# A change to a kernel

A Trainium2 kernel in Tile. Each change is traced through the code before it is run; then its result is given, and at the end why.

## The inputs

From the reference program:

~~~python
D_MODEL = 1024
BATCH = 1
SEQ = 512
DEPTH = 2
HEAD_DIM = 64
RET_HEADS = 8
DIL_HEADS = 8
SB_HEADS = D_MODEL // HEAD_DIM
RET_WIDTH = RET_HEADS * HEAD_DIM
DIL_WIDTH = DIL_HEADS * HEAD_DIM
SB_WIDTH = SB_HEADS * HEAD_DIM
HYB_IN = 4 * RET_WIDTH + 3 * DIL_WIDTH
D_FF = 2816
BLOCK = 128
RET_CHUNK = 128
RET_ROPE_THETA = 10000.0
ROPE_THETA = 500000.0
ROPE_DIM = HEAD_DIM // 4
DILATED_PATTERNS = ((128, 1), (512, 4), (2048, 16))
NORM_EPS = 1e-6
GN_EPS = 1e-5
N_EVEN = (DEPTH + 1) // 2
N_ODD = DEPTH // 2
kernel_name = "hybrid_retention_dilated_stickbreaking_macaron"
_drawn_inputs = setup_inputs
def setup_inputs(seed: int = 0) -> dict:
    key = jax.random.key(seed)
    ks = jax.random.split(key, 16)
    f32 = jnp.float32
    def gain(k, shape):
        return 1.0 + 0.02 * jax.random.normal(k, shape, f32)
    def dense(k, shape, fan_in):
        return jax.random.normal(k, shape, f32) * (fan_in ** -0.5)
    return {
        'x': jax.random.normal(ks[0], (BATCH, SEQ, D_MODEL), f32),
        'ffn1_norm': gain(ks[1], (DEPTH, D_MODEL)),
        'ffn1_w_in': dense(ks[2], (DEPTH, D_MODEL, 2 * D_FF), D_MODEL),
        'ffn1_w_out': dense(ks[3], (DEPTH, D_FF, D_MODEL), D_FF),
        'mix_norm': gain(ks[4], (DEPTH, D_MODEL)),
        'ffn2_norm': gain(ks[5], (DEPTH, D_MODEL)),
        'ffn2_w_in': dense(ks[6], (DEPTH, D_MODEL, 2 * D_FF), D_MODEL),
        'ffn2_w_out': dense(ks[7], (DEPTH, D_FF, D_MODEL), D_FF),
        'hyb_w_in': dense(ks[8], (N_EVEN, D_MODEL, HYB_IN), D_MODEL),
        'ret_gn': gain(ks[9], (N_EVEN, RET_WIDTH)),
        'hyb_w_out': dense(ks[10], (N_EVEN, RET_WIDTH + DIL_WIDTH, D_MODEL), RET_WIDTH + DIL_WIDTH),
        'sb_w_in': dense(ks[11], (N_ODD, D_MODEL, 3 * SB_WIDTH), D_MODEL),
        'sb_w_out': dense(ks[12], (N_ODD, SB_WIDTH, D_MODEL), SB_WIDTH),
        'final_norm': gain(ks[13], (D_MODEL,)),
    }
def setup_inputs(seed=0):
    import zlib
    import numpy as np
    out = dict(_drawn_inputs(seed))
    spreads = {}
    factors = {'ffn1_norm': 4.032, 'ffn2_norm': 5.363, 'ret_gn': 25.967, 'final_norm': 7.548}
    for name, (base, spread) in spreads.items():
        noise = np.random.default_rng([zlib.crc32(name.encode()), seed]).standard_normal(out[name].shape)
        drawn = base * np.exp(spread * noise) if base else spread * noise
        out[name] = __import__('jax').numpy.asarray(drawn.astype(out[name].dtype))
    for name, factor in factors.items():
        out[name] = (out[name] * factor).astype(out[name].dtype)
    return out
~~~

## The kernel

This version passes the check below.

~~~python
from contextlib import ExitStack
import numpy as np
import concourse.bass as bass
import concourse.tile as tile
from concourse import mybir
from concourse._compat import with_exitstack
F32 = mybir.dt.float32
F32R = mybir.dt.float32r
AF = mybir.ActivationFunctionType
ALU = mybir.AluOpType
P = 128
SEQ = 512
D = 1024
DFF = 2816
KC = D // P
FC = DFF // P
NB = SEQ // P
DH = 64
NEG = -1.0e30
NORM_EPS = 1e-6
GN_EPS = 1e-5
@with_exitstack
def trunk(ctx: ExitStack, tc: tile.TileContext, a: dict, out: bass.AP):
    nc = tc.nc
    cpool = ctx.enter_context(tc.tile_pool(name="cpool", bufs=1))
    wraw = ctx.enter_context(tc.tile_pool(name="wraw", bufs=3))
    whi = ctx.enter_context(tc.tile_pool(name="whi", bufs=3))
    wlo = ctx.enter_context(tc.tile_pool(name="wlo", bufs=3))
    hpool = ctx.enter_context(tc.tile_pool(name="hpool", bufs=1))
    big = ctx.enter_context(tc.tile_pool(name="big", bufs=22))
    tmp = ctx.enter_context(tc.tile_pool(name="tmp", bufs=12))
    psa = ctx.enter_context(tc.tile_pool(name="psa", bufs=4, space=bass.MemoryType.PSUM))
    pst = ctx.enter_context(tc.tile_pool(name="pst", bufs=4, space=bass.MemoryType.PSUM))
    count = [0]
    def nm(s):
        count[0] += 1
        return f"{s}_{count[0]}"
    def T(shape=(P, SEQ), dt=F32):
        return tmp.tile(list(shape), dt, tag="tmp", name=nm("tmp"))
    def B(shape, dt):
        return big.tile(list(shape), dt, tag="big", name=nm("big"))
    def ACC():
        return psa.tile([P, SEQ], F32, tag="acc", name=nm("acc"))
    def ATT():
        return pst.tile([P, SEQ], F32, tag="att", name=nm("att"))
    def f32(ap):
        return ap.bitcast(F32)
    act = {"set": None, "load": None, "used": []}
    nosync = mybir.DependencyInfo(mybir.DependencyClass.NoSync, mybir.DependencyReason.DATA)
    def act_set(name):
        if act["set"] == name:
            return
        ld = nc.scalar.preload_act_table_set(name)
        for i in act["used"]:
            tc.add_manual_dep(ld.ins, i.name, nosync, reason="table set order")
        act.update(set=name, load=ld.ins, used=[])
    def func(o, i, f, **kw):
        r = nc.scalar.activation(out=o, in_=i, func=f, **kw)
        tc.add_manual_dep(r.ins, act["load"].name, nosync, reason="table set order")
        act["used"].append(r.ins)
        return r
    LNEXP = "natural_log_exp_and_others"
    SILU = "silu_and_others"
    def const(name, cols, dt=F32):
        t = cpool.tile([P, cols], F32, tag=name, name=name)
        nc.sync.dma_start(t, a[name])
        return t
    def const_r(name, cols):
        t = cpool.tile([P, cols], F32R, tag=name, name=name)
        raw = T((P, cols))
        nc.sync.dma_start(raw, a[name])
        nc.vector.tensor_copy(t, raw)
        return t
    gains = const("gains", 60)
    x = []
    for c in range(KC):
        t = hpool.tile([P, SEQ], F32, tag=f"x{c}", name=f"x{c}")
        nc.sync.dma_start(t, a["xT"][c])
        x.append(t)
    ones_ms = const("ones_ms", P)
    bd = const("bd", P)
    ident = const("ident", P)
    ident_r = const_r("ident", P) if False else None
    eps_n = cpool.tile([P, 1], F32, tag="eps_n", name="eps_n")
    nc.vector.memset(eps_n, NORM_EPS)
    eps_g = cpool.tile([P, 1], F32, tag="eps_g", name="eps_g")
    nc.vector.memset(eps_g, GN_EPS)
    one = cpool.tile([P, 1], F32, tag="one", name="one")
    nc.vector.memset(one, 1.0)
    lo_turn = [0]
    def weight(src, cols):
        raw = wraw.tile([P, 1024], F32, tag="wraw", name=nm("wraw"))
        hi = whi.tile([P, 1024], F32R, tag="whi", name=nm("whi"))
        lo = wlo.tile([P, 1024], F32R, tag="wlo", name=nm("wlo"))
        nc.sync.dma_start(raw[:, :cols], src)
        nc.scalar.copy(out=hi[:, :cols], in_=raw[:, :cols])
        nc.gpsimd.tensor_tensor(out=lo[:, :cols], in0=raw[:, :cols], in1=f32(hi[:, :cols]), op=ALU.subtract)
        return hi, lo
    def mm3(ps, whl, col, rhs_hi, rhs_lo, first, last):
        h, l = whl
        nc.tensor.matmul(ps, h[:, col:col + P], rhs_hi, start=first, stop=False)
        nc.tensor.matmul(ps, h[:, col:col + P], rhs_lo, start=False, stop=False)
        nc.tensor.matmul(ps, l[:, col:col + P], rhs_hi, start=False, stop=last)
    def split(hi, lo, src):
        nc.scalar.copy(out=hi, in_=src)
        nc.vector.tensor_tensor(out=lo, in0=src, in1=f32(hi), op=ALU.subtract)
    hh = [hpool.tile([P, 2, SEQ], F32R, tag=f"h{c}", name=f"h{c}") for c in range(KC)]
    def rstd(ps, eps, eps_t):
        act_set(LNEXP)
        l = T()
        func(l, ps, AF.Ln, bias=eps_t)
        r0 = T()
        func(r0, l, AF.Exp, scale=-0.5)
        b = T()
        nc.vector.scalar_tensor_tensor(out=b, in0=ps, scalar=eps, in1=r0, op0=ALU.add, op1=ALU.mult)
        nc.vector.scalar_tensor_tensor(out=b, in0=b, scalar=-0.5, in1=r0, op0=ALU.mult, op1=ALU.mult)
        r = T()
        nc.vector.scalar_tensor_tensor(out=r, in0=b, scalar=1.5, in1=r0, op0=ALU.add, op1=ALU.mult)
        return r
    def norm_chunk(c, gcol, ss, want_h=True):
        g = gains[:, gcol + c:gcol + c + 1]
        if want_h:
            hi, lo = hh[c][:, 0, :], hh[c][:, 1, :]
            nc.scalar.activation(out=hi, in_=x[c], func=AF.Copy, scale=g)
            nc.vector.scalar_tensor_tensor(out=lo, in0=x[c], scalar=g, in1=f32(hi), op0=ALU.mult, op1=ALU.subtract)
        if c == 0:
            nc.scalar.activation(out=ss, in_=x[c], func=AF.Square)
        else:
            s = T()
            nc.scalar.activation(out=s, in_=x[c], func=AF.Square)
            nc.vector.tensor_add(out=ss, in0=ss, in1=s)
    def norm_r(ss):
        ps = ATT()
        nc.tensor.matmul(ps, ones_ms, ss, start=True, stop=True)
        return rstd(ps, NORM_EPS, eps_n)
    def norm_start():
        return hpool.tile([P, SEQ], F32, tag="ss", name=nm("ss"))
    rt = [hpool.tile([P, SEQ], F32, tag=f"r{i}", name=f"r{i}") for i in range(1)]
    def proj_tile(src, ps):
        w = weight(src, D)
        for k in range(KC):
            mm3(ps, w, k * P, hh[k][:, 0, :], hh[k][:, 1, :], k == 0, k == KC - 1)
    def out_proj(wsrc, n, chunks, scale, gcol, want_h=True):
        ss = norm_start()
        pieces = []
        left, at = n, 0
        while left:
            m = min(left, 8 if left % 7 or left > 14 else 7)
            pieces.append((at, m))
            at, left = at + m, left - m
        for d in range(KC):
            ps = ACC()
            for p0, m in pieces:
                w = weight(wsrc[d][:, p0 * P:(p0 + m) * P], m * P)
                for j in range(m):
                    f = p0 + j
                    mm3(ps, w, j * P, chunks[f][:, 0, :], chunks[f][:, 1, :], f == 0, f == n - 1)
            nc.vector.scalar_tensor_tensor(out=x[d], in0=ps, scalar=scale, in1=x[d], op0=ALU.mult, op1=ALU.add)
            norm_chunk(d, gcol, ss, want_h)
        return ss
    def ffn(ss, w_in, w_out, gcol_next, want_h=True):
        r = norm_r(ss)
        act_set(SILU)
        us = []
        for f in range(FC):
            pg, pu = ACC(), ACC()
            proj_tile(w_in[f], pg)
            t1 = T()
            nc.vector.tensor_mul(out=t1, in0=pg, in1=r)
            s = T()
            func(s, t1, AF.Silu)
            proj_tile(w_in[FC + f], pu)
            t2 = T()
            nc.vector.tensor_mul(out=t2, in0=pu, in1=r)
            nc.vector.tensor_mul(out=t2, in0=t2, in1=s)
            u = B((P, 2, SEQ), F32R)
            split(u[:, 0, :], u[:, 1, :], t2)
            us.append(u)
        return out_proj(w_out, FC, us, 0.5, gcol_next, want_h)
    def token_r(r):
        pt = ATT()
        for t in range(NB):
            nc.tensor.transpose(pt[:, t * P:(t + 1) * P], r[:, t * P:(t + 1) * P], ident)
        rtm = T((P, NB))
        nc.vector.tensor_copy(rtm, pt.rearrange("p (b c) -> p b c", c=P)[:, :, 0])
        return rtm
    def values(wsrc, rtm):
        pv = [ACC() for _ in range(NB)]
        for u in range(4):
            h, l = weight(wsrc[u], 1024)
            for kk in range(2):
                k = 2 * u + kk
                wh, wl = h[:, kk * 512:kk * 512 + 512], l[:, kk * 512:kk * 512 + 512]
                for t in range(NB):
                    hi, lo = hh[k][:, 0, t * P:(t + 1) * P], hh[k][:, 1, t * P:(t + 1) * P]
                    nc.tensor.matmul(pv[t], hi, wh, start=k == 0, stop=False)
                    nc.tensor.matmul(pv[t], hi, wl, start=False, stop=False)
                    nc.tensor.matmul(pv[t], lo, wh, start=False, stop=k == KC - 1)
        vs = []
        for t in range(NB):
            v = B((P, 8, 2, DH), F32R)
            src = pv[t].rearrange("p (h d) -> p h d", d=DH)
            rc = rtm[:, t:t + 1]
            nc.scalar.activation(out=v[:, :, 0, :], in_=src, func=AF.Copy, scale=rc)
            nc.vector.scalar_tensor_tensor(out=v[:, :, 1, :], in0=src, scalar=rc, in1=f32(v[:, :, 0, :]),
                                           op0=ALU.mult, op1=ALU.subtract)
            vs.append(v)
        return vs
    def qk3(ps, st, st_sl, mv, mv_sl, base, last=True):
        rows = slice(base, base + DH)
        nc.tensor.matmul(ps, st[rows, 0, st_sl], mv[rows, 0, mv_sl], start=True, stop=False)
        nc.tensor.matmul(ps, st[rows, 0, st_sl], mv[rows, 1, mv_sl], start=False, stop=False)
        nc.tensor.matmul(ps, st[rows, 1, st_sl], mv[rows, 0, mv_sl], start=False, stop=last)
    def pv_mm(po, v, hd, j, ahl, n, first, last):
        st = v[:, hd, :, :].rearrange("p a d -> p (a d)")
        nc.tensor.matmul(po[:, SEQ - n:], st, ahl[:, 0, :n], start=first, stop=False, skip_group_check=True)
        nc.tensor.matmul(po[:, SEQ - n:], st, ahl[:, 1, :n], start=False, stop=last, skip_group_check=True)
    def fold(o, po, base):
        t = T()
        oth = DH - base
        nc.scalar.copy(out=t[base:base + DH, :], in_=po[oth:oth + DH, :])
        nc.vector.tensor_add(out=o[base:base + DH, :], in0=po[base:base + DH, :], in1=t[base:base + DH, :])
    def qk_plain(src, rr):
        ps = ACC()
        proj_tile(src, ps)
        y = T()
        nc.vector.tensor_mul(out=y, in0=ps, in1=rr)
        q = B((P, 2, SEQ), F32R)
        split(q[:, 0, :], q[:, 1, :], y)
        return q
    def qk_rot(src, cs, mask):
        ps = ACC()
        proj_tile(src, ps)
        sh = T()
        nc.vector.stream_shuffle(sh, ps, mask)
        t1 = T()
        nc.vector.tensor_mul(out=t1, in0=ps, in1=cs[:, 0, :])
        nc.gpsimd.tensor_tensor(out=sh, in0=sh, in1=cs[:, 1, :], op=ALU.mult)
        nc.vector.tensor_add(out=t1, in0=t1, in1=sh)
        q = B((P, 2, SEQ), F32R)
        split(q[:, 0, :], q[:, 1, :], t1)
        return q
    def rot_tables(name, r):
        cs = B((P, 2, SEQ), F32)
        nc.sync.dma_start(cs.rearrange("p a t -> p (a t)"), a[name])
        for i in range(2):
            nc.gpsimd.tensor_tensor(out=cs[:, i, :], in0=cs[:, i, :], in1=r, op=ALU.mult)
        return cs
    def hybrid(ss, gcol_next):
        r = norm_r(ss)
        rtm = token_r(r)
        act_set(SILU)
        gates = []
        for p in range(4):
            ps = ACC()
            proj_tile(a["hyb_g"][p], ps)
            g = T()
            nc.vector.tensor_mul(out=g, in0=ps, in1=r)
            if p % 2 == 0:
                gg = B((P, 2, SEQ), F32)
            gates.append(gg[:, p % 2, :])
            func(gates[-1], g, AF.Silu)
        act_set(LNEXP)
        rv = values(a["hyb_rv"], rtm)
        rot_r = rot_tables("rot_ret", r)
        sw_r = [(i + 16) % 32 for i in range(32)]
        rot_d = rot_tables("rot_dil", r)
        sw_d = [i + 8 if i < 8 else i - 8 if i < 16 else i for i in range(32)]
        outs = []
        for p in range(4):
            q = qk_rot(a["hyb_rq"][p], rot_r, sw_r)
            k = qk_rot(a["hyb_rk"][p], rot_r, sw_r)
            dec = B((P, 2, SEQ), F32)
            nc.sync.dma_start(dec.rearrange("p a t -> p (a t)"), a["decay"][p])
            o = T()
            for e in range(2):
                po = ATT()
                for j in range(NB):
                    n = SEQ - j * P
                    ps = ATT()
                    qk3(ps[:, :n], k, slice(j * P, j * P + P), q, slice(j * P, SEQ), e * DH)
                    t = T()
                    nc.vector.tensor_mul(out=t[:, :n], in0=ps[:, :n], in1=dec[:, e, :n])
                    ah = B((P, 2, SEQ), F32R)
                    split(ah[:, 0, :n], ah[:, 1, :n], t[:, :n])
                    pv_mm(po, rv[j], 2 * p + e, j, ah, n, j == 0, j == NB - 1)
                fold(o, po, e * DH)
            mu = ATT()
            nc.tensor.matmul(mu, bd, o, start=True, stop=True)
            nc.vector.tensor_sub(out=o, in0=o, in1=mu)
            sq = T()
            nc.scalar.activation(out=sq, in_=o, func=AF.Square)
            var = ATT()
            nc.tensor.matmul(var, bd, sq, start=True, stop=True)
            rs = rstd(var, GN_EPS, eps_g)
            nc.vector.scalar_tensor_tensor(out=rs, in0=rs, scalar=gains[:, 56 + p:57 + p], in1=gates[p],
                                           op0=ALU.mult, op1=ALU.mult)
            nc.vector.tensor_mul(out=o, in0=o, in1=rs)
            oo = B((P, 2, SEQ), F32R)
            split(oo[:, 0, :], oo[:, 1, :], o)
            outs.append(oo)
        dv = values(a["hyb_dv"], rtm)
        dmask = B((P, SEQ), F32)
        nc.sync.dma_start(dmask, a["dmask"])
        for p in range(4):
            q = qk_rot(a["hyb_dq"][p], rot_d, sw_d)
            k = qk_rot(a["hyb_dk"][p], rot_d, sw_d)
            o = T()
            for e in range(2):
                pt = []
                pns = []
                for i in range(NB):
                    n = (i + 1) * P
                    ps = ATT()
                    qk3(ps[:, :n], q, slice(i * P, n), k, slice(0, n), e * DH)
                    s = T()
                    m = T((P, 1))
                    nc.vector.scalar_tensor_tensor(out=s[:, :n], in0=ps[:, :n], scalar=0.125,
                                                   in1=dmask[:, SEQ - n:], op0=ALU.mult, op1=ALU.add)
                    nc.vector.tensor_reduce(out=m, in_=s[:, :n], axis=mybir.AxisListType.X, op=ALU.max,
                                            negate=True)
                    den = T((P, 1))
                    func(s[:, :n], s[:, :n], AF.Exp, bias=m, accum_out=den)
                    rd = T((P, 1))
                    nc.vector.reciprocal(rd, den)
                    nc.gpsimd.tensor_scalar(s[:, :n], s[:, :n], rd, None, op0=ALU.mult)
                    pns.append(s)
                po = ATT()
                for j in range(NB):
                    n = SEQ - j * P
                    pt = ATT()
                    for i in range(j, NB):
                        nc.tensor.transpose(pt[:, (i - j) * P:(i - j + 1) * P], pns[i][:, j * P:j * P + P], ident)
                    ah = B((P, 2, SEQ), F32R)
                    split(ah[:, 0, :n], ah[:, 1, :n], pt[:, :n])
                    pv_mm(po, dv[j], 2 * p + e, j, ah, n, j == 0, j == NB - 1)
                fold(o, po, e * DH)
            oo = B((P, 2, SEQ), F32R)
            split(oo[:, 0, :], oo[:, 1, :], o)
            outs.append(oo)
        return out_proj(a["hyb_o"], 8, outs, 1.0, gcol_next)
    tri = const_r("tri", P)
    nones = const_r("nones", P)
    idr = const_r("ident", P) if False else cpool.tile([P, P], F32R, tag="idr", name="idr")
    nc.vector.tensor_copy(idr, ident)
    cmask = const_r("cmask", P)
    def stick(ss, gcol_next):
        r = norm_r(ss)
        rtm = token_r(r)
        r8 = hpool.tile([P, SEQ], F32, tag="r8", name="r8")
        nc.scalar.mul(out=r8, in_=r, mul=0.125)
        act_set(LNEXP)
        vs = [values(a["sb_v"][g], rtm) for g in range(2)]
        outs = []
        for p in range(8):
            q = qk_plain(a["sb_q"][p], r8)
            k = qk_plain(a["sb_k"][p], r)
            o = T()
            for e in range(2):
                sps = {}
                zs = {}
                po = ACC()
                for j in reversed(range(NB)):
                    n = SEQ - j * P
                    z = ATT()
                    zs[j] = z
                    qk3(z[:, :n], k, slice(j * P, j * P + P), q, slice(j * P, SEQ), e * DH, last=False)
                    nc.tensor.matmul(z[:, :P], idr, cmask, start=False, stop=True)
                    t = T()
                    nc.scalar.activation(out=t[:, :n], in_=z[:, :n], func=AF.Abs)
                    func(t[:, :n], t[:, :n], AF.Exp, scale=-1.0)
                    func(t[:, :n], t[:, :n], AF.Ln, bias=one)
                    nc.vector.scalar_tensor_tensor(out=t[:, :n], in0=z[:, :n], scalar=0.0, in1=t[:, :n],
                                                   op0=ALU.max, op1=ALU.add)
                    sp = B((P, 2, SEQ), F32R)
                    split(sp[:, 0, :n], sp[:, 1, :n], t[:, :n])
                    sps[j] = sp
                    for jj in range(NB - 1, j, -1):
                        m = SEQ - jj * P
                        for c in range(2):
                            nc.tensor.matmul(z[:, n - m:n], nones, sps[jj][:, c, :m], start=False, stop=False,
                                             skip_group_check=True)
                    for c in range(2):
                        nc.tensor.matmul(z[:, :n], tri, sp[:, c, :n], start=False, stop=c == 1,
                                         skip_group_check=True)
                    w = T()
                    func(w[:, :n], z[:, :n], AF.Exp)
                    ah = B((P, 2, SEQ), F32R)
                    split(ah[:, 0, :n], ah[:, 1, :n], w[:, :n])
                    sps[("a", j)] = ah
                for j in range(NB):
                    pv_mm(po, vs[p // 4][j], (2 * p + e) % 8, j, sps[("a", j)], SEQ - j * P, j == 0, j == NB - 1)
                fold(o, po, e * DH)
            oo = B((P, 2, SEQ), F32R)
            split(oo[:, 0, :], oo[:, 1, :], o)
            outs.append(oo)
        return out_proj(a["sb_o"], 8, outs, 1.0, gcol_next)
    ss = norm_start()
    for c in range(KC):
        norm_chunk(c, 0, ss)
    for l in range(2):
        ss = ffn(ss, a["f1_in"][l], a["f1_out"][l], 24 * l + 8)
        ss = (hybrid if l == 0 else stick)(ss, 24 * l + 16)
        ss = ffn(ss, a["f2_in"][l], a["f2_out"][l], 24 * (l + 1), want_h=l == 0)
    r = norm_r(ss)
    for c in range(KC):
        y = T()
        nc.vector.scalar_tensor_tensor(out=y, in0=x[c], scalar=gains[:, 48 + c:49 + c], in1=r,
                                       op0=ALU.mult, op1=ALU.mult)
        nc.sync.dma_start(out[c], y)
def _constants():
    f = np.float32
    i = np.arange(P)
    c = {}
    c["ones_ms"] = np.full((P, P), 1.0 / D, f)
    c["bd"] = ((i[:, None] // DH == i[None, :] // DH) / DH).astype(f)
    c["ident"] = np.eye(P, dtype=f)
    c["tri"] = np.where(i[:, None] >= i[None, :], f(-1), f(0)).astype(f)
    c["nones"] = np.full((P, P), -1, f)
    c["cmask"] = np.where(i[:, None] < i[None, :], f(0), f(NEG)).astype(f)
    t = np.arange(SEQ, dtype=f)
    def angles(half, theta):
        inv = f(1.0) / (f(theta) ** (np.arange(half, dtype=f) / f(half)))
        return t[None, :] * inv[:, None].astype(f)
    ang = angles(32, 10000.0)
    cos, sin = np.cos(ang), np.sin(ang)
    rows_c, rows_s = np.zeros((P, SEQ), f), np.zeros((P, SEQ), f)
    for p in range(P):
        g, j = (p % DH) // 32, p % 32
        rows_c[p] = cos[g * 16 + j % 16]
        rows_s[p] = sin[g * 16 + j % 16] * (-1 if j < 16 else 1)
    c["rot_ret"] = np.concatenate([rows_c, rows_s], 1)
    ang = angles(8, 500000.0)
    cos, sin = np.cos(ang), np.sin(ang)
    rows_c, rows_s = np.ones((P, SEQ), f), np.zeros((P, SEQ), f)
    for p in range(P):
        j = p % DH
        if j < 16:
            rows_c[p] = cos[j % 8]
            rows_s[p] = sin[j % 8] * (-1 if j < 8 else 1)
    c["rot_dil"] = np.concatenate([rows_c, rows_s], 1)
    d = np.arange(SEQ)[None, :] - i[:, None]
    dec = np.zeros((8, P, SEQ), np.float64)
    for h in range(8):
        lg = np.log1p(-(2.0 ** (-5.0 - h)))
        dec[h] = np.where(d >= 0, np.exp(np.maximum(d, 0) * lg) * DH ** -0.5, 0.0)
    c["decay"] = dec.reshape(4, 2, P, SEQ).transpose(0, 2, 1, 3).reshape(4, P, 2 * SEQ).astype(f)
    dist = i[:, None] + (SEQ - P) - np.arange(SEQ)[None, :]
    mult = ((dist <= 128).astype(int) + (dist % 4 == 0) * (dist <= 512) + (dist % 16 == 0) * (dist <= 2048)) * (dist >= 0)
    c["dmask"] = np.where(mult > 0, np.log(np.maximum(mult, 1)), NEG).astype(f)
    return {k: np.ascontiguousarray(v, dtype=f) for k, v in c.items()}
def _layout(i):
    def g(n):
        return np.asarray(i[n])
    def cols(w):
        n = w.shape[-1] // P
        return np.ascontiguousarray(w.reshape(KC, P, n, P).transpose(2, 1, 0, 3).reshape(n, P, D))
    def rows(w):
        n = w.shape[0] // P
        return np.ascontiguousarray(w.reshape(n, P, KC, P).transpose(2, 1, 0, 3).reshape(KC, P, n * P))
    def vals(w):
        return np.ascontiguousarray(w.reshape(4, 2, P, 512).transpose(0, 2, 1, 3).reshape(4, P, 1024))
    o = {"xT": np.ascontiguousarray(g("x")[0].T.reshape(KC, P, SEQ))}
    for n, s in (("f1", "ffn1"), ("f2", "ffn2")):
        w = g(s + "_w_in")
        o[n + "_in"] = np.stack([cols(w[l]) for l in range(2)])
        w = g(s + "_w_out")
        o[n + "_out"] = np.stack([rows(w[l]) for l in range(2)])
    w = g("hyb_w_in")[0]
    e = np.arange(DH)
    half = np.where(e % 32 < 16, (e // 32) * 16 + e % 32, 32 + (e // 32) * 16 + e % 32 - 16)
    perm = (np.arange(8)[:, None] * DH + half[None, :]).reshape(-1)
    o["hyb_rq"] = cols(w[:, :512][:, perm])
    o["hyb_rk"] = cols(w[:, 512:1024][:, perm])
    o["hyb_rv"] = vals(w[:, 1024:1536])
    o["hyb_g"] = cols(w[:, 1536:2048])
    o["hyb_dq"] = cols(w[:, 2048:2560])
    o["hyb_dk"] = cols(w[:, 2560:3072])
    o["hyb_dv"] = vals(w[:, 3072:3584])
    o["hyb_o"] = rows(g("hyb_w_out")[0])
    w = g("sb_w_in")[0]
    o["sb_q"] = cols(w[:, :1024])
    o["sb_k"] = cols(w[:, 1024:2048])
    o["sb_v"] = np.stack([vals(w[:, 2048:2560]), vals(w[:, 2560:])])
    o["sb_o"] = rows(g("sb_w_out")[0])
    def gc(v):
        return v.reshape(-1, P).T
    f1, mx, f2 = g("ffn1_norm"), g("mix_norm"), g("ffn2_norm")
    parts = []
    for l in range(2):
        parts += [gc(f1[l]), gc(mx[l]), gc(f2[l])]
    parts += [gc(g("final_norm")), gc(g("ret_gn")[0])]
    o["gains"] = np.ascontiguousarray(np.concatenate(parts, 1))
    return o
def kernel(**inputs):
    import concourse.bacc as _bacc
    from concourse.bass_utils import run_bass_kernel_spmd as _run
    arrays = {**_layout(inputs), **_constants()}
    nc = _bacc.Bacc("TRN2", target_bir_lowering=False, num_devices=1)
    args = {
        n: nc.dram_tensor(n, v.shape, mybir.dt.from_np(v.dtype), kind="ExternalInput").ap()
        for n, v in arrays.items()
    }
    out = nc.dram_tensor("outT", (KC, P, SEQ), F32, kind="ExternalOutput").ap()
    with tile.TileContext(nc) as tc:
        trunk(tc, args, out)
    r = _run(nc, [arrays], core_ids=[0])
    got = r.results[0]["outT"]
    return np.ascontiguousarray(got.reshape(D, SEQ).T)[None]
~~~

## The check

Each version is built for the chip and then run in the instruction-level simulator with its race detector on. The run must end, and the outputs must be finite and agree with the reference within bounds. A version can fail by a data race, a semaphore race, a deadlock, NaN or inf, wrong values, a read of memory that it has not written, or a refusal by the build. The simulator fills memory that was never written with NaN and refuses most reads of bytes that still belong to an earlier tile. Tile gives a tile its slot at its first write; tiles of one tag take their slots in the order in which the code first writes them, while other ready work may be reordered; a deadlock over slots is found when the kernel is built.

## Change 1, to the kernel above

~~~diff
--- before.py
+++ after.py
@@ -29,8 +29,8 @@
     hpool = ctx.enter_context(tc.tile_pool(name="hpool", bufs=1))
     big = ctx.enter_context(tc.tile_pool(name="big", bufs=22))
     tmp = ctx.enter_context(tc.tile_pool(name="tmp", bufs=12))
-    psa = ctx.enter_context(tc.tile_pool(name="psa", bufs=4, space=bass.MemoryType.PSUM))
-    pst = ctx.enter_context(tc.tile_pool(name="pst", bufs=4, space=bass.MemoryType.PSUM))
+    psa = ctx.enter_context(tc.tile_pool(name="psa", bufs=3, space=bass.MemoryType.PSUM))
+    pst = ctx.enter_context(tc.tile_pool(name="pst", bufs=5, space=bass.MemoryType.PSUM))
     count = [0]
     def nm(s):
         count[0] += 1
@@ -80,7 +80,6 @@
     ones_ms = const("ones_ms", P)
     bd = const("bd", P)
     ident = const("ident", P)
-    ident_r = const_r("ident", P) if False else None
     eps_n = cpool.tile([P, 1], F32, tag="eps_n", name="eps_n")
     nc.vector.memset(eps_n, NORM_EPS)
     eps_g = cpool.tile([P, 1], F32, tag="eps_g", name="eps_g")
@@ -103,6 +102,9 @@
         nc.tensor.matmul(ps, l[:, col:col + P], rhs_hi, start=False, stop=last)
     def split(hi, lo, src):
         nc.scalar.copy(out=hi, in_=src)
+        nc.vector.tensor_tensor(out=lo, in0=src, in1=f32(hi), op=ALU.subtract)
+    def split_pool(hi, lo, src):
+        nc.gpsimd.tensor_copy(out=hi, in_=src)
         nc.vector.tensor_tensor(out=lo, in0=src, in1=f32(hi), op=ALU.subtract)
     hh = [hpool.tile([P, 2, SEQ], F32R, tag=f"h{c}", name=f"h{c}") for c in range(KC)]
     def rstd(ps, eps, eps_t):
@@ -135,7 +137,6 @@
         return rstd(ps, NORM_EPS, eps_n)
     def norm_start():
         return hpool.tile([P, SEQ], F32, tag="ss", name=nm("ss"))
-    rt = [hpool.tile([P, SEQ], F32, tag=f"r{i}", name=f"r{i}") for i in range(1)]
     def proj_tile(src, ps):
         w = weight(src, D)
         for k in range(KC):
@@ -181,54 +182,68 @@
         pt = ATT()
         for t in range(NB):
             nc.tensor.transpose(pt[:, t * P:(t + 1) * P], r[:, t * P:(t + 1) * P], ident)
-        rtm = T((P, NB))
+        rtm = cpool.tile([P, NB], F32, tag="rtm", name=nm("rtm"))
         nc.vector.tensor_copy(rtm, pt.rearrange("p (b c) -> p b c", c=P)[:, :, 0])
         return rtm
     def values(wsrc, rtm):
-        pv = [ACC() for _ in range(NB)]
-        for u in range(4):
+        pv = [ACC(), ACC()]
+        for u in range(2):
             h, l = weight(wsrc[u], 1024)
-            for kk in range(2):
-                k = 2 * u + kk
-                wh, wl = h[:, kk * 512:kk * 512 + 512], l[:, kk * 512:kk * 512 + 512]
+            for kk in range(4):
+                k = 4 * u + kk
+                wh, wl = h[:, kk * 256:kk * 256 + 256], l[:, kk * 256:kk * 256 + 256]
                 for t in range(NB):
                     hi, lo = hh[k][:, 0, t * P:(t + 1) * P], hh[k][:, 1, t * P:(t + 1) * P]
-                    nc.tensor.matmul(pv[t], hi, wh, start=k == 0, stop=False)
-                    nc.tensor.matmul(pv[t], hi, wl, start=False, stop=False)
-                    nc.tensor.matmul(pv[t], lo, wh, start=False, stop=k == KC - 1)
+                    o = pv[t // 2][:, (t % 2) * 256:(t % 2) * 256 + 256]
+                    nc.tensor.matmul(o, hi, wh, start=k == 0, stop=False, skip_group_check=True)
+                    nc.tensor.matmul(o, hi, wl, start=False, stop=False, skip_group_check=True)
+                    nc.tensor.matmul(o, lo, wh, start=False, stop=k == KC - 1, skip_group_check=True)
         vs = []
         for t in range(NB):
-            v = B((P, 8, 2, DH), F32R)
-            src = pv[t].rearrange("p (h d) -> p h d", d=DH)
+            if t % 2 == 0:
+                vv = B((P, 2, 4, 2, DH), F32R)
+            v = vv[:, t % 2]
+            src = pv[t // 2][:, (t % 2) * 256:(t % 2) * 256 + 256].rearrange("p (h d) -> p h d", d=DH)
             rc = rtm[:, t:t + 1]
             nc.scalar.activation(out=v[:, :, 0, :], in_=src, func=AF.Copy, scale=rc)
             nc.vector.scalar_tensor_tensor(out=v[:, :, 1, :], in0=src, scalar=rc, in1=f32(v[:, :, 0, :]),
                                            op0=ALU.mult, op1=ALU.subtract)
             vs.append(v)
         return vs
-    def qk3(ps, st, st_sl, mv, mv_sl, base, last=True):
+    BANKS = ("B0", "B1", "C", "A0", "A1")
+    PARTS = {"A0": [(0, 0, 0)], "A1": [(1, 0, 0)], "B0": [(0, 1, 0), (0, 3, 384)], "B1": [(1, 1, 0), (1, 3, 384)],
+             "C": [(0, 2, 0), (1, 2, 256)]}
+    WHERE = {(e, j): (b, at) for b, ps in PARTS.items() for e, j, at in ps}
+    def size(j):
+        return SEQ - j * P
+    def qk3(ps, st, st_sl, mv, mv_sl, base, first=True, last=True):
         rows = slice(base, base + DH)
-        nc.tensor.matmul(ps, st[rows, 0, st_sl], mv[rows, 0, mv_sl], start=True, stop=False)
-        nc.tensor.matmul(ps, st[rows, 0, st_sl], mv[rows, 1, mv_sl], start=False, stop=False)
-        nc.tensor.matmul(ps, st[rows, 1, st_sl], mv[rows, 0, mv_sl], start=False, stop=last)
-    def pv_mm(po, v, hd, j, ahl, n, first, last):
-        st = v[:, hd, :, :].rearrange("p a d -> p (a d)")
-        nc.tensor.matmul(po[:, SEQ - n:], st, ahl[:, 0, :n], start=first, stop=False, skip_group_check=True)
-        nc.tensor.matmul(po[:, SEQ - n:], st, ahl[:, 1, :n], start=False, stop=last, skip_group_check=True)
-    def fold(o, po, base):
-        t = T()
-        oth = DH - base
-        nc.scalar.copy(out=t[base:base + DH, :], in_=po[oth:oth + DH, :])
-        nc.vector.tensor_add(out=o[base:base + DH, :], in0=po[base:base + DH, :], in1=t[base:base + DH, :])
+        nc.tensor.matmul(ps, st[rows, 0, st_sl], mv[rows, 0, mv_sl], start=first, stop=False, skip_group_check=True)
+        nc.tensor.matmul(ps, st[rows, 0, st_sl], mv[rows, 1, mv_sl], start=False, stop=False, skip_group_check=True)
+        nc.tensor.matmul(ps, st[rows, 1, st_sl], mv[rows, 0, mv_sl], start=False, stop=last, skip_group_check=True)
+    def attend(v, p, banks, o):
+        for e in range(2):
+            po = ACC()
+            for j in range(NB):
+                b, at = WHERE[e, j]
+                n = size(j)
+                st = v[j][:, 2 * (p % 2) + e, :, :].rearrange("p a d -> p (a d)")
+                for c in range(2):
+                    nc.tensor.matmul(po[:, SEQ - n:], st, banks[b][:, c, at:at + n], start=j == 0 and c == 0,
+                                     stop=j == NB - 1 and c == 1, skip_group_check=True)
+            t = T()
+            rows, oth = slice(e * DH, e * DH + DH), slice(DH - e * DH, 2 * DH - e * DH)
+            nc.scalar.copy(out=t[rows, :], in_=po[oth, :])
+            nc.vector.tensor_add(out=o[rows, :], in0=po[rows, :], in1=t[rows, :])
     def qk_plain(src, rr):
         ps = ACC()
         proj_tile(src, ps)
         y = T()
         nc.vector.tensor_mul(out=y, in0=ps, in1=rr)
         q = B((P, 2, SEQ), F32R)
-        split(q[:, 0, :], q[:, 1, :], y)
+        split_pool(q[:, 0, :], q[:, 1, :], y)
         return q
-    def qk_rot(src, cs, mask):
+    def qk_rot(src, cs, mask, scale=1.0):
         ps = ACC()
         proj_tile(src, ps)
         sh = T()
@@ -236,9 +251,11 @@
         t1 = T()
         nc.vector.tensor_mul(out=t1, in0=ps, in1=cs[:, 0, :])
         nc.gpsimd.tensor_tensor(out=sh, in0=sh, in1=cs[:, 1, :], op=ALU.mult)
-        nc.vector.tensor_add(out=t1, in0=t1, in1=sh)
+        nc.gpsimd.tensor_tensor(out=t1, in0=t1, in1=sh, op=ALU.add)
         q = B((P, 2, SEQ), F32R)
-        split(q[:, 0, :], q[:, 1, :], t1)
+        nc.scalar.activation(out=q[:, 0, :], in_=t1, func=AF.Copy, scale=scale)
+        nc.vector.scalar_tensor_tensor(out=q[:, 1, :], in0=t1, scalar=scale, in1=f32(q[:, 0, :]),
+                                       op0=ALU.mult, op1=ALU.subtract)
         return q
     def rot_tables(name, r):
         cs = B((P, 2, SEQ), F32)
@@ -246,6 +263,74 @@
         for i in range(2):
             nc.gpsimd.tensor_tensor(out=cs[:, i, :], in0=cs[:, i, :], in1=r, op=ALU.mult)
         return cs
+    sw_r = [(i + 16) % 32 for i in range(32)]
+    sw_d = [i + 8 if i < 8 else i - 8 if i < 16 else i for i in range(32)]
+    def retention_core(p, q, k, v, gate, outs):
+        dec = B((P, 2, SEQ), F32)
+        nc.sync.dma_start(dec.rearrange("p a t -> p (a t)"), a["decay"][p])
+        banks = {}
+        for b in BANKS:
+            ps = ATT()
+            for i, (e, j, at) in enumerate(PARTS[b]):
+                n = size(j)
+                qk3(ps[:, at:at + n], k, slice(j * P, j * P + P), q, slice(j * P, SEQ), e * DH)
+            t = T()
+            for e, j, at in PARTS[b]:
+                n = size(j)
+                nc.vector.tensor_mul(out=t[:, at:at + n], in0=ps[:, at:at + n], in1=dec[:, e, :n])
+            banks[b] = B((P, 2, SEQ), F32R)
+            split(banks[b][:, 0, :], banks[b][:, 1, :], t)
+        o = T()
+        attend(v, p, banks, o)
+        mu = ATT()
+        nc.tensor.matmul(mu, bd, o, start=True, stop=True)
+        nc.vector.tensor_sub(out=o, in0=o, in1=mu)
+        sq = T()
+        nc.scalar.activation(out=sq, in_=o, func=AF.Square)
+        var = ATT()
+        nc.tensor.matmul(var, bd, sq, start=True, stop=True)
+        rs = rstd(var, GN_EPS, eps_g)
+        nc.vector.scalar_tensor_tensor(out=rs, in0=rs, scalar=gains[:, 56 + p:57 + p], in1=gate,
+                                       op0=ALU.mult, op1=ALU.mult)
+        nc.vector.tensor_mul(out=o, in0=o, in1=rs)
+        oo = B((P, 2, SEQ), F32R)
+        split_pool(oo[:, 0, :], oo[:, 1, :], o)
+        outs.append(oo)
+    QPARTS = {"A0": [(0, 3, 0)], "A1": [(1, 3, 0)], "B0": [(0, 2, 0), (0, 0, 384)], "B1": [(1, 2, 0), (1, 0, 384)],
+              "C": [(0, 1, 0), (1, 1, 256)]}
+    def dilated_core(p, q, k, v, dmask, outs):
+        rows = {}
+        for b in BANKS:
+            ps = ATT()
+            s = T()
+            for e, i, at in QPARTS[b]:
+                n = (i + 1) * P
+                qk3(ps[:, at:at + n], q, slice(i * P, n), k, slice(0, n), e * DH)
+            for e, i, at in QPARTS[b]:
+                n = (i + 1) * P
+                sl = slice(at, at + n)
+                st = T((P, 4))
+                nc.vector.tensor_tensor(out=s[:, sl], in0=ps[:, sl], in1=dmask[:, SEQ - n:], op=ALU.add)
+                nc.vector.tensor_reduce(out=st[:, 0:1], in_=s[:, sl], axis=mybir.AxisListType.X, op=ALU.max,
+                                        negate=True)
+                func(s[:, sl], s[:, sl], AF.Exp, bias=st[:, 0:1], accum_out=st[:, 1:2])
+                nc.vector.reciprocal(st[:, 2:3], st[:, 1:2])
+                nc.gpsimd.tensor_scalar(s[:, sl], s[:, sl], st[:, 2:3], None, op0=ALU.mult)
+                rows[e, i] = s[:, sl]
+        banks = {}
+        for b in BANKS:
+            pt = ATT()
+            for e, j, at in PARTS[b]:
+                for i in range(j, NB):
+                    nc.tensor.transpose(pt[:, at + (i - j) * P:at + (i - j + 1) * P], rows[e, i][:, j * P:j * P + P],
+                                        ident)
+            banks[b] = B((P, 2, SEQ), F32R)
+            split(banks[b][:, 0, :], banks[b][:, 1, :], pt)
+        o = T()
+        attend(v, p, banks, o)
+        oo = B((P, 2, SEQ), F32R)
+        split_pool(oo[:, 0, :], oo[:, 1, :], o)
+        outs.append(oo)
     def hybrid(ss, gcol_next):
         r = norm_r(ss)
         rtm = token_r(r)
@@ -261,139 +346,86 @@
             gates.append(gg[:, p % 2, :])
             func(gates[-1], g, AF.Silu)
         act_set(LNEXP)
-        rv = values(a["hyb_rv"], rtm)
         rot_r = rot_tables("rot_ret", r)
-        sw_r = [(i + 16) % 32 for i in range(32)]
         rot_d = rot_tables("rot_dil", r)
-        sw_d = [i + 8 if i < 8 else i - 8 if i < 16 else i for i in range(32)]
         outs = []
-        for p in range(4):
-            q = qk_rot(a["hyb_rq"][p], rot_r, sw_r)
-            k = qk_rot(a["hyb_rk"][p], rot_r, sw_r)
-            dec = B((P, 2, SEQ), F32)
-            nc.sync.dma_start(dec.rearrange("p a t -> p (a t)"), a["decay"][p])
-            o = T()
-            for e in range(2):
-                po = ATT()
-                for j in range(NB):
-                    n = SEQ - j * P
-                    ps = ATT()
-                    qk3(ps[:, :n], k, slice(j * P, j * P + P), q, slice(j * P, SEQ), e * DH)
-                    t = T()
-                    nc.vector.tensor_mul(out=t[:, :n], in0=ps[:, :n], in1=dec[:, e, :n])
-                    ah = B((P, 2, SEQ), F32R)
-                    split(ah[:, 0, :n], ah[:, 1, :n], t[:, :n])
-                    pv_mm(po, rv[j], 2 * p + e, j, ah, n, j == 0, j == NB - 1)
-                fold(o, po, e * DH)
-            mu = ATT()
-            nc.tensor.matmul(mu, bd, o, start=True, stop=True)
-            nc.vector.tensor_sub(out=o, in0=o, in1=mu)
-            sq = T()
-            nc.scalar.activation(out=sq, in_=o, func=AF.Square)
-            var = ATT()
-            nc.tensor.matmul(var, bd, sq, start=True, stop=True)
-            rs = rstd(var, GN_EPS, eps_g)
-            nc.vector.scalar_tensor_tensor(out=rs, in0=rs, scalar=gains[:, 56 + p:57 + p], in1=gates[p],
-                                           op0=ALU.mult, op1=ALU.mult)
-            nc.vector.tensor_mul(out=o, in0=o, in1=rs)
-            oo = B((P, 2, SEQ), F32R)
-            split(oo[:, 0, :], oo[:, 1, :], o)
-            outs.append(oo)
-        dv = values(a["hyb_dv"], rtm)
-        dmask = B((P, SEQ), F32)
-        nc.sync.dma_start(dmask, a["dmask"])
-        for p in range(4):
-            q = qk_rot(a["hyb_dq"][p], rot_d, sw_d)
-            k = qk_rot(a["hyb_dk"][p], rot_d, sw_d)
-            o = T()
-            for e in range(2):
-                pt = []
-                pns = []
-                for i in range(NB):
-                    n = (i + 1) * P
-                    ps = ATT()
-                    qk3(ps[:, :n], q, slice(i * P, n), k, slice(0, n), e * DH)
-                    s = T()
-                    m = T((P, 1))
-                    nc.vector.scalar_tensor_tensor(out=s[:, :n], in0=ps[:, :n], scalar=0.125,
-                                                   in1=dmask[:, SEQ - n:], op0=ALU.mult, op1=ALU.add)
-                    nc.vector.tensor_reduce(out=m, in_=s[:, :n], axis=mybir.AxisListType.X, op=ALU.max,
-                                            negate=True)
-                    den = T((P, 1))
-                    func(s[:, :n], s[:, :n], AF.Exp, bias=m, accum_out=den)
-                    rd = T((P, 1))
-                    nc.vector.reciprocal(rd, den)
-                    nc.gpsimd.tensor_scalar(s[:, :n], s[:, :n], rd, None, op0=ALU.mult)
-                    pns.append(s)
-                po = ATT()
-                for j in range(NB):
-                    n = SEQ - j * P
-                    pt = ATT()
-                    for i in range(j, NB):
-                        nc.tensor.transpose(pt[:, (i - j) * P:(i - j + 1) * P], pns[i][:, j * P:j * P + P], ident)
-                    ah = B((P, 2, SEQ), F32R)
-                    split(ah[:, 0, :n], ah[:, 1, :n], pt[:, :n])
-                    pv_mm(po, dv[j], 2 * p + e, j, ah, n, j == 0, j == NB - 1)
-                fold(o, po, e * DH)
-            oo = B((P, 2, SEQ), F32R)
-            split(oo[:, 0, :], oo[:, 1, :], o)
-            outs.append(oo)
+        vs = {}
+        def prep(i):
+            p = i % 4
+            if i < 4:
+                if p % 2 == 0:
+                    vs[i // 2] = values(a["hyb_rv"][p // 2], rtm)
+                return (qk_rot(a["hyb_rq"][p], rot_r, sw_r), qk_rot(a["hyb_rk"][p], rot_r, sw_r))
+            if p % 2 == 0:
+                vs[i // 2] = values(a["hyb_dv"][p // 2], rtm)
+            return (qk_rot(a["hyb_dq"][p], rot_d, sw_d, 0.125), qk_rot(a["hyb_dk"][p], rot_d, sw_d))
+        for i in range(8):
+            if i == 3:
+                dmask = B((P, SEQ), F32)
+                nc.sync.dma_start(dmask, a["dmask"])
+            q, k = prep(i)
+            if i < 4:
+                retention_core(i, q, k, vs[i // 2], gates[i], outs)
+            else:
+                dilated_core(i - 4, q, k, vs[i // 2], dmask, outs)
         return out_proj(a["hyb_o"], 8, outs, 1.0, gcol_next)
     tri = const_r("tri", P)
     nones = const_r("nones", P)
-    idr = const_r("ident", P) if False else cpool.tile([P, P], F32R, tag="idr", name="idr")
+    idr = cpool.tile([P, P], F32R, tag="idr", name="idr")
     nc.vector.tensor_copy(idr, ident)
-    cmask = const_r("cmask", P)
+    def stick_core(p, q, k, v, cm, outs):
+        zs, sps, banks = {}, {}, {}
+        for b in BANKS:
+            z = zs[b] = ATT()
+            w0, wn = {"A": (5, 3), "B": (0, 4), "C": (3, 4)}[b[0]]
+            nc.tensor.matmul(z[:, :wn * P], idr, cm[:, w0 * P:(w0 + wn) * P], start=True, stop=False,
+                             skip_group_check=True)
+            for e, j, at in PARTS[b]:
+                n = size(j)
+                qk3(z[:, at:at + n], k, slice(j * P, j * P + P), q, slice(j * P, SEQ), e * DH, first=False)
+            t = T()
+            nc.scalar.activation(out=t, in_=z, func=AF.Abs)
+            func(t, t, AF.Exp, scale=-1.0)
+            func(t, t, AF.Ln, bias=one)
+            nc.vector.scalar_tensor_tensor(out=t, in0=z, scalar=0.0, in1=t, op0=ALU.max, op1=ALU.add)
+            sps[b] = B((P, 2, SEQ), F32R)
+            split_pool(sps[b][:, 0, :], sps[b][:, 1, :], t)
+        for b in BANKS:
+            z = zs[b]
+            for e, j, at in PARTS[b]:
+                n = size(j)
+                for jj in range(NB - 1, j - 1, -1):
+                    m = size(jj)
+                    sb, sat = WHERE[e, jj]
+                    for c in range(2):
+                        nc.tensor.matmul(z[:, at + n - m:at + n], tri if jj == j else nones, sps[sb][:, c, sat:sat + m],
+                                         start=False, stop=jj == j and c == 1, skip_group_check=True)
+            w = T()
+            func(w, z, AF.Exp)
+            banks[b] = B((P, 2, SEQ), F32R)
+            split_pool(banks[b][:, 0, :], banks[b][:, 1, :], w)
+        o = T()
+        attend(v, p, banks, o)
+        oo = B((P, 2, SEQ), F32R)
+        split_pool(oo[:, 0, :], oo[:, 1, :], o)
+        outs.append(oo)
     def stick(ss, gcol_next):
         r = norm_r(ss)
         rtm = token_r(r)
         r8 = hpool.tile([P, SEQ], F32, tag="r8", name="r8")
         nc.scalar.mul(out=r8, in_=r, mul=0.125)
         act_set(LNEXP)
-        vs = [values(a["sb_v"][g], rtm) for g in range(2)]
+        cm = B((P, 1024), F32R)
+        raw = B((P, 1024), F32)
+        nc.sync.dma_start(raw, a["cmask"])
+        nc.vector.tensor_copy(cm, raw)
         outs = []
         for p in range(8):
+            if p % 2 == 0:
+                v = values(a["sb_v"][p // 2], rtm)
             q = qk_plain(a["sb_q"][p], r8)
             k = qk_plain(a["sb_k"][p], r)
-            o = T()
-            for e in range(2):
-                sps = {}
-                zs = {}
-                po = ACC()
-                for j in reversed(range(NB)):
-                    n = SEQ - j * P
-                    z = ATT()
-                    zs[j] = z
-                    qk3(z[:, :n], k, slice(j * P, j * P + P), q, slice(j * P, SEQ), e * DH, last=False)
-                    nc.tensor.matmul(z[:, :P], idr, cmask, start=False, stop=True)
-                    t = T()
-                    nc.scalar.activation(out=t[:, :n], in_=z[:, :n], func=AF.Abs)
-                    func(t[:, :n], t[:, :n], AF.Exp, scale=-1.0)
-                    func(t[:, :n], t[:, :n], AF.Ln, bias=one)
-                    nc.vector.scalar_tensor_tensor(out=t[:, :n], in0=z[:, :n], scalar=0.0, in1=t[:, :n],
-                                                   op0=ALU.max, op1=ALU.add)
-                    sp = B((P, 2, SEQ), F32R)
-                    split(sp[:, 0, :n], sp[:, 1, :n], t[:, :n])
-                    sps[j] = sp
-                    for jj in range(NB - 1, j, -1):
-                        m = SEQ - jj * P
-                        for c in range(2):
-                            nc.tensor.matmul(z[:, n - m:n], nones, sps[jj][:, c, :m], start=False, stop=False,
-                                             skip_group_check=True)
-                    for c in range(2):
-                        nc.tensor.matmul(z[:, :n], tri, sp[:, c, :n], start=False, stop=c == 1,
-                                         skip_group_check=True)
-                    w = T()
-                    func(w[:, :n], z[:, :n], AF.Exp)
-                    ah = B((P, 2, SEQ), F32R)
-                    split(ah[:, 0, :n], ah[:, 1, :n], w[:, :n])
-                    sps[("a", j)] = ah
-                for j in range(NB):
-                    pv_mm(po, vs[p // 4][j], (2 * p + e) % 8, j, sps[("a", j)], SEQ - j * P, j == 0, j == NB - 1)
-                fold(o, po, e * DH)
-            oo = B((P, 2, SEQ), F32R)
-            split(oo[:, 0, :], oo[:, 1, :], o)
-            outs.append(oo)
+            stick_core(p, q, k, v, cm, outs)
         return out_proj(a["sb_o"], 8, outs, 1.0, gcol_next)
     ss = norm_start()
     for c in range(KC):
@@ -417,7 +449,9 @@
     c["ident"] = np.eye(P, dtype=f)
     c["tri"] = np.where(i[:, None] >= i[None, :], f(-1), f(0)).astype(f)
     c["nones"] = np.full((P, P), -1, f)
-    c["cmask"] = np.where(i[:, None] < i[None, :], f(0), f(NEG)).astype(f)
+    cm = np.zeros((P, 8, P), f)
+    cm[:, [0, 3, 5]] = np.where(i[:, None] < i[None, :], f(0), f(NEG))[:, None, :]
+    c["cmask"] = cm.reshape(P, 8 * P)
     t = np.arange(SEQ, dtype=f)
     def angles(half, theta):
         inv = f(1.0) / (f(theta) ** (np.arange(half, dtype=f) / f(half)))
@@ -459,7 +493,8 @@
         n = w.shape[0] // P
         return np.ascontiguousarray(w.reshape(n, P, KC, P).transpose(2, 1, 0, 3).reshape(KC, P, n * P))
     def vals(w):
-        return np.ascontiguousarray(w.reshape(4, 2, P, 512).transpose(0, 2, 1, 3).reshape(4, P, 1024))
+        n = w.shape[1] // 256
+        return np.ascontiguousarray(w.reshape(2, 4, P, n, 256).transpose(3, 0, 2, 1, 4).reshape(n, 2, P, 1024))
     o = {"xT": np.ascontiguousarray(g("x")[0].T.reshape(KC, P, SEQ))}
     for n, s in (("f1", "ffn1"), ("f2", "ffn2")):
         w = g(s + "_w_in")
@@ -481,7 +516,7 @@
     w = g("sb_w_in")[0]
     o["sb_q"] = cols(w[:, :1024])
     o["sb_k"] = cols(w[:, 1024:2048])
-    o["sb_v"] = np.stack([vals(w[:, 2048:2560]), vals(w[:, 2560:])])
+    o["sb_v"] = vals(w[:, 2048:])
     o["sb_o"] = rows(g("sb_w_out")[0])
     def gc(v):
         return v.reshape(-1, P).T
~~~

### Trace

**Step 1. Hunks in order.**
- Pools: `psa` 4→3, `pst` 4→5, 8 banks in all.
- Dropped: unused `ident_r`, never-written `rt`. Added: `split_pool`, with its hi copy on GpSimd.
- `token_r`: `rtm` moves from tag "tmp" to a `cpool` tag.
- `values`: 4 heads per call, two ACC banks each holding two token blocks, two weight loads, two `vv` tiles.
- `BANKS/PARTS/WHERE`: ten (e, j) score blocks packed into five banks. `qk3` gains `first`; `attend` replaces `pv_mm` and `fold`.
- `qk_rot`: `scale`, and a GpSimd add.
- New `retention_core`, `dilated_core`, `stick_core`; `hybrid` and `stick` loop over them.
- Host: `cmask` becomes [128, 1024]; `vals` gives [n, 2, 128, 1024].

**Step 2. Space.** Do eight banks still fit? 3 + 5 = 8 of 2 KiB each. In SBUF the change drops `rt` and the 512-byte `cmask` constant and adds a 16-byte-wide `rtm`; `raw` and `cm` take existing big slots (1024 × 4 = 4096 bytes, the slot size). No growth of note.

**Step 3. Host layouts.** `w.reshape(2, 4, P, n, 256).transpose(3, 0, 2, 1, 4)` has row index u·512 + kk·128 + p, so k = 4u + kk, as the kernel reads it. For the hybrid n = 2, index `p // 2`; for stick n = 4, index 0..3. Head `2 * (p % 2) + e` is 0..3 within a 4-head group. The indices agree.

**Step 4. `values`, by hand.** The lines are
`o = pv[t // 2][:, (t % 2) * 256:(t % 2) * 256 + 256]` and
`nc.tensor.matmul(o, hi, wh, start=k == 0, stop=False, skip_group_check=True)`.
Is each sum over k = 0..7 kept? Each ACC tile is [128, 512] fp32, 2048 bytes, exactly one bank, so t = 0 and t = 1 share `pv[0]`, and t = 2 and t = 3 share `pv[1]`. All outputs cover 128 partitions, hence the same four quadrants.

First trip, k = 0:
- t = 0: `hi·wh` with start clears the bank's bits, writes columns 0–255 and sets their bits. `hi·wl` and `lo·wh` add.
- t = 1: `hi·wh` also has start=True. The Trainium skill's PSUM page states that a `first_mm` matmul clears the written-bits over the whole 2 KiB bank in the quadrants written, not just its own columns. Bits of columns 0–255 are now clear while their data stay. Columns 256–511 are written and their bits set.
- t = 2 and t = 3 repeat this in `pv[1]`.

Second trip, k = 1:
- t = 0: `hi·wh` with start=False meets clear bits in columns 0–255, so it overwrites. The whole k = 0 contribution of token block 0 is gone. The next two matmuls add.
- t = 1: bits are set; it adds as meant.

Middle trip k = 4 (u = 1, kk = 0) and last trip k = 7: every bit is set and all matmuls add. At the end t = 1 and t = 3 hold eight terms; t = 0 and t = 2 hold only k = 1..7.

Could a different order rescue it? The writes are on TensorE, whose matmuls complete in program order. For t = 0 to survive, t = 1's start would have to come after t = 0's whole sum or precede t = 0's matmuls; in the second case t = 0's own start would clear t = 1's bits, and t = 1 would lose its k = 0 terms unless it finished its whole sum first. `skip_group_check=True` only silences the group check. The loss is therefore real: in every `values` call, tokens 0–127 and 256–383 have V computed without the first 128 of 1024 input channels.

**Step 5. Does the loss reach the output?** About one eighth of the variance of V is missing for half the tokens, in retention, dilated and stick attention alike. `attend` multiplies these V tiles, `out_proj` adds the result into `x`. Nothing rescales it away: the values are finite, with a relative error near a third in those V rows. In retention the group norm subtracts the mean and normalises direction-blind magnitude, and `ret_gn` is multiplied by 25.967, so the error is carried strongly. Finite and wrong.

**Step 6. Other shared banks: clears.** In `retention_core` bank B0 holds (0,1) in 0–383 and (0,3) in 384–511. Each `qk3` finishes its three matmuls before the next start, so the later clear removes bits of a completed sum and leaves its data. In `attend`, start comes only at j = 0, c = 0 over all 512 columns. In `stick_core` the `cm` matmul alone starts; for A banks it covers 384 columns, and columns 384–511 have clear bits, so the first `qk3` matmul overwrites there and later ones add. Mask blocks 0, 3 and 5 land at the diagonals: B at 0 and 384, C at 0 and 256, A at 0. These sums are sound.

**Step 7. Bank C and row tiles.** `"C": [(0, 2, 0), (1, 2, 256)]` sends a K = 64 matmul on rows 0–63 and then one on rows 64–127 to one bank. The skill's PSUM page says that different row tiles may not write one bank at the same time, and that such writes raised a collision. Does anything separate them? Both are TensorE instructions, ordered only by the queue, and no line puts a wait between e = 0 and e = 1. This is an open hazard for all three cores, dependent on overlap and on whether the simulator models row-tile concurrency, which the printed lines do not show.

**Step 8. Slots.** Big, stick at p = 7 in the second loop: v 2, sps 5, banks 5, outs 7 make 19; `cm`, q and k have had their last reads in the first loop. Hybrid at i = 7: rot_d 1, v 2, outs 7, dmask 1, q/k 2, banks 5, oo 1 make 19 of 22. Tmp in `dilated_core`: five `s` tiles persist, while each `st` frees after its `tensor_scalar`, within 12. ATT: five `z` live at once in five slots, released in order by their final Exp. ACC needs two at most for `values`, within three. No cycle appears.

**Step 9. Operands and reads.** `split_pool` is given SBUF tiles only (`y`, `o`, `t`, `w`), never PSUM. The dilated split of `pt` uses ScalarE and VectorE. PARTS and QPARTS both fill all 512 columns (512; 384 + 128; 256 + 256), so full-width `split` and Exp read written bytes.

**Step 10. Weighing.** The lost k = 0 terms occur on every schedule; the bank C overlap depends on timing and on the simulator's model. The forecast is finite outputs that miss the reference, with a bank conflict as the main rival.

Verdict before the run: it gives wrong values (chance of passing: 4 in 100).

### Result

The version failed with a data race.

~~~text
PsumBankConflict: PSUM bank conflict (core 0): PE WRITE(att_430_2888) and the earlier PE WRITE(att_430_2888) both use PSUM bank 3, partitions 0-31, and nothing orders them: the earlier instruction is PE instruction #1845 and engine PE is only synchronized with PE instructions through #1830. PSUM collision: two Tensor Engine matmuls from different row tiles (stationary operands at SBUF partitions 0 and 64, tiling mode 64x128) write the same PSUM bank quadrant (partitions 0-127 and 0-127) without ordering. The PE array runs different row tiles of one tiling mode concurrently; on trn2 this is NRT error 1004 (PSUM_COLLISION) at 4 or more fp32 columns per matmul and silently wrong sums at 1-2 columns.
Prior Instruction I-2891 :  PE Matmult out=[dt.float32@att_430_2888_set:[[512, 128], [1, 256]]] in=[dt.float32r@big_415_2817_set+256:[[1024, 64], [1, 256]], dt.float32r@big_422_2857_set+768:[[1024, 64], [1, 128]]] start_tensor_calc=False stop_tensor_calc=True tile_size=(64, 128) tile_position=(0, 0) 
Current Instruction I-2892 :  PE Matmult out=[dt.float32@att_430_2888_set+256:[[512, 128], [1, 256]]] in=[dt.float32r@big_415_2817_set+65792:[[1024, 64], [1, 256]], dt.float32r@big_422_2857_set+65792:[[1024, 64], [1, 128]]] start_tensor_calc=True stop_tensor_calc=False tile_size=(64, 128) tile_position=(64, 0) 
~~~

## Trying a fix

Step 7 found it: in att_430_2888 the e = 0 matmul I-2891 (row 0) and the e = 1 matmul I-2892 (row 64, columns from 256) share bank 3 unordered. Reading each part between them supplies the order. Step 4's second clearing start is mended too.

~~~diff
--- before.py
+++ after.py
@@ -196,5 +196,5 @@
                     hi, lo = hh[k][:, 0, t * P:(t + 1) * P], hh[k][:, 1, t * P:(t + 1) * P]
                     o = pv[t // 2][:, (t % 2) * 256:(t % 2) * 256 + 256]
-                    nc.tensor.matmul(o, hi, wh, start=k == 0, stop=False, skip_group_check=True)
+                    nc.tensor.matmul(o, hi, wh, start=k == 0 and t % 2 == 0, stop=False, skip_group_check=True)
                     nc.tensor.matmul(o, hi, wl, start=False, stop=False, skip_group_check=True)
                     nc.tensor.matmul(o, lo, wh, start=False, stop=k == KC - 1, skip_group_check=True)
@@ -272,10 +272,8 @@
         for b in BANKS:
             ps = ATT()
-            for i, (e, j, at) in enumerate(PARTS[b]):
-                n = size(j)
-                qk3(ps[:, at:at + n], k, slice(j * P, j * P + P), q, slice(j * P, SEQ), e * DH)
             t = T()
             for e, j, at in PARTS[b]:
                 n = size(j)
+                qk3(ps[:, at:at + n], k, slice(j * P, j * P + P), q, slice(j * P, SEQ), e * DH)
                 nc.vector.tensor_mul(out=t[:, at:at + n], in0=ps[:, at:at + n], in1=dec[:, e, :n])
             banks[b] = B((P, 2, SEQ), F32R)
@@ -307,6 +305,4 @@
                 n = (i + 1) * P
                 qk3(ps[:, at:at + n], q, slice(i * P, n), k, slice(0, n), e * DH)
-            for e, i, at in QPARTS[b]:
-                n = (i + 1) * P
                 sl = slice(at, at + n)
                 st = T((P, 4))
@@ -381,9 +377,9 @@
             nc.tensor.matmul(z[:, :wn * P], idr, cm[:, w0 * P:(w0 + wn) * P], start=True, stop=False,
                              skip_group_check=True)
+            t = T()
             for e, j, at in PARTS[b]:
                 n = size(j)
                 qk3(z[:, at:at + n], k, slice(j * P, j * P + P), q, slice(j * P, SEQ), e * DH, first=False)
-            t = T()
-            nc.scalar.activation(out=t, in_=z, func=AF.Abs)
+                nc.scalar.activation(out=t[:, at:at + n], in_=z[:, at:at + n], func=AF.Abs)
             func(t, t, AF.Exp, scale=-1.0)
             func(t, t, AF.Ln, bias=one)
~~~

The VectorE or ScalarE read waits for the e = 0 matmuls, and bank tracking makes the e = 1 matmul wait for that read, in all three cores. The parts still fill 512 columns, and no tile is added. In values only the even block clears the bank, so the odd block overwrites first and both keep eight terms. The remaining risks are a dependency missed for disjoint columns and a further fault that the race hid. Chance of passing: 84 in 100.

The patched version passed the check.

The run confirms that with both mends the check passes; on a chip the patched version was not run. The race is cured, since a VectorE or ScalarE read now stands between the two row tiles of bank C in all three cores. The merged loops also order the two parts of `B0` and of `B1`, which share a row tile and need no wait. No run tested the `values` hunk alone.

## Why change 1 failed

The Trainium skill's PSUM page gives the deciding rule: different row tiles may not write one bank quadrant at the same time, and software has to order them. Disjoint columns do not help, and TensorE's queue order does not supply that order. Before the change, `ps = ATT()` and `z = ATT()` stood inside `for e in range(2)`, so the K = 64 matmuls of each score tile came from a single row tile.

On a chip. The change would be at risk too: that page measured error 1004 at four or more columns, and here there are 256.

The trace in hindsight. Step 7 quoted the right bank and rule, then left it as "an open hazard", "dependent on overlap and on whether the simulator models row-tile concurrency". Step 10 therefore ranked it below the `values` loss. That was the error. The check runs a race detector, which objects to the missing order itself, and `rows = slice(base, base + DH)` with bank C shows that no wait stands there on any schedule. Wrong values would be noticed only when the finished outputs are compared, while retention's scores come long before that.

Step 4's fault is genuine by the PSUM page's clearing rule, though the failed run did not get as far as showing it. The patched version lacks it: with `and t % 2 == 0`, only the first matmul in each bank clears, and the odd block finds its bits clear and overwrites.

Step 1 also miscounted: `PARTS` holds eight (e, j) score blocks, two e by four j, not ten. The forecast did not rest on that number.

To carry over. When score blocks are packed into shared PSUM banks, list for each bank the SBUF start partition of every stationary operand; matmuls from two row tiles of one tiling mode in one bank quadrant with no wait or explicit drain between them are a race, even at disjoint columns.
